# A change to a kernel

A Trainium2 kernel in Tile. Each change is traced through the code before it is run; then its result is given, and at the end why.

## The inputs

From the reference program:

~~~python
D_MODEL = 2048
BATCH = 1
SEQ = 256
DEPTH = 1
CHUNK = 64
D_BRANCH = D_MODEL // 2
HEAD_DIM = 64
RWKV_HEADS = D_BRANCH // HEAD_DIM
ATTN_HEADS = D_BRANCH // HEAD_DIM
LORA_DECAY = 64
LORA_ICLR = 64
DECAY_SCALE = 0.606531
PAST_CHUNKS = 8
PAST = PAST_CHUNKS * CHUNK
BAND = (PAST_CHUNKS + 1) * CHUNK
REL_CLIP = 256
N_BRANCH = 2
NORM_EPS = 1e-6
GN_EPS = 64e-5
IN_SIZES = (D_BRANCH,) * 8 + (D_MODEL,) * 2
D_IN = sum(IN_SIZES)
kernel_name = "hybrid_rwkv7_chunkattn_gated_block"
_first_inputs = setup_inputs
_narrow_inputs = setup_inputs
~~~

The reference program's inputs, by name, type and shape:

~~~text
x: float32 [1, 256, 2048]
pre_norm_g: float32 [1, 2048]
post_norm_g: float32 [1, 2048]
w_in: float32 [1, 2048, 12288]
mu_rkv: float32 [1, 3, 1024]
mu_wa: float32 [1, 2, 2048]
w0: float32 [1, 1024]
w1: float32 [1, 2048, 64]
w2: float32 [1, 64, 1024]
a0: float32 [1, 1024]
a1: float32 [1, 2048, 64]
a2: float32 [1, 64, 1024]
k_k: float32 [1, 1024]
k_a: float32 [1, 1024]
r_k: float32 [1, 16, 64]
ln_x_g: float32 [1, 1024]
ln_x_b: float32 [1, 1024]
rel_bias: float32 [1, 16, 513]
w_branch_rwkv: float32 [1, 1024, 2048]
w_branch_attn: float32 [1, 1024, 2048]
b_merge: float32 [1, 2, 2048]
w_out: float32 [1, 2048, 2048]
~~~

## The kernel

This version passes the check below.

~~~python
from collections import deque
from contextlib import ExitStack
import concourse.bass as bass
import concourse.tile as tile
from concourse import mybir
from concourse.masks import make_identity
from concourse._compat import with_exitstack
F32 = mybir.dt.float32
F32R = mybir.dt.float32r
AF = mybir.ActivationFunctionType
ALU = mybir.AluOpType
AX = mybir.AxisListType
PSUM = bass.MemoryType.PSUM
DRAM = bass.MemoryType.DRAM
QF = 2
QB = 3
PO = 1000
P = 128
D = 2048
DB = 1024
T = 256
C = 64
KT = D // P
KB = DB // P
DECAY = 0.606531
NORM_EPS = 1e-6
GN_EPS = 64e-5
V_PRE, V_MUW, V_MUA = 0, 16, 32
V_MUR, V_MUK, V_MUV = 48, 56, 64
V_A0, V_KK, V_KA, V_RK, V_LG, V_LB = 72, 80, 88, 96, 104, 112
V_BR, V_BA = 120, 136
NV = 152
O_R, O_K, O_V, O_ZR, O_Q, O_KA, O_VA, O_ZA, O_MR, O_MA = (
    0, 1024, 2048, 3072, 4096, 5120, 6144, 7168, 8192, 10240)
@with_exitstack
def kernel_body(ctx: ExitStack, tc, x, xt, vecs, w_in, wa1, w2, a2, w0, rel, w_br, w_ba, w_out, post_g, out):
    nc = tc.nc
    PE, ACT, DVE, POOL = nc.tensor, nc.scalar, nc.vector, nc.gpsimd
    cp = ctx.enter_context(tc.tile_pool(name="cp", bufs=1))
    st = ctx.enter_context(tc.tile_pool(name="st", bufs=3))
    bg = ctx.enter_context(tc.tile_pool(name="bg", bufs=1))
    tp = ctx.enter_context(tc.tile_pool(name="tp", bufs=2))
    pm = ctx.enter_context(tc.tile_pool(name="pm", bufs=3, space=PSUM))
    ps = ctx.enter_context(tc.tile_pool(name="ps", bufs=5, space=PSUM))
    dr = ctx.enter_context(tc.tile_pool(name="dr", bufs=2, space=DRAM))
    def small(name):
        return ps.tile([P, 512], F32, tag="sm", name=name)
    def col(t, o):
        return t[:, o:o + 1]
    def split(h, l, src):
        ACT.activation(h, src, AF.Copy)
        DVE.tensor_tensor(l, src, h.bitcast(F32), op=ALU.subtract)
    def w_load(src, k0, c0, nm):
        t = st.tile([P, 4, 256], F32, tag="raw", name=f"raw_{nm}", bufs=4)
        nc.sync.dma_start(t, src[k0 * P:(k0 + 4) * P, c0:c0 + 256].rearrange("(k p) c -> p k c", p=P))
        return t
    def chunks(src, ktiles, c0, nm):
        return [lambda g=g: w_load(src, g * 4, c0, f"{nm}{g}") for g in range(ktiles // 4)]
    vt = cp.tile([P, NV], F32, name="vt")
    nc.scalar.dma_start(vt, vecs)
    hth = bg.tile([P, KT, T], F32R, tag="hth", name="hth")
    htl = bg.tile([P, KT, T], F32R, tag="htl", name="htl")
    xT = [bg.tile([P, 8, T], F32, tag=t, name=f"xT_{t}") for t in ("UV", "R")]
    warm = cp.tile([P, 2], F32, name="warm")
    DVE.memset(warm, 1.0)
    ACT.activation(warm[:, 0:1], warm[:, 1:2], AF.Sqrt)
    def first_raw(g):
        def f():
            xg = xT[g // 2][:, (g % 2) * 4:(g % 2) * 4 + 4, :]
            raw = st.tile([P, 4, 256], F32, tag="raw", name=f"raw_first{g}", bufs=4)
            step = 2 if g == 0 else 4
            for k in range(0, 4, step):
                rows = slice((4 * g + k) * P, (4 * g + k + step) * P)
                nc.sync.dma_start(xg[:, k:k + step, :], xt[rows, :].rearrange("(k p) t -> p k t", p=P))
                nc.sync.dma_start(raw[:, k:k + step, :], w_in[rows, O_K:O_K + 256].rearrange("(k p) c -> p k c", p=P))
            for k in range(4):
                kk = 4 * g + k
                ACT.activation(hth[:, kk, :], xg[:, k, :], AF.Copy, scale=col(vt, V_PRE + kk))
                DVE.scalar_tensor_tensor(htl[:, kk, :], xg[:, k, :], col(vt, V_PRE + kk), hth[:, kk, :].bitcast(F32),
                                         op0=ALU.mult, op1=ALU.subtract)
            return raw
        return f
    ident = cp.tile([P, P], F32, name="ident")
    make_identity(nc, ident)
    ones = cp.tile([P, P], F32, name="ones")
    POOL.memset(ones, 1.0)
    onesb = cp.tile([P, P], F32, name="onesb")
    POOL.memset(onesb, 0.0)
    POOL.memset(onesb[0:64, 0:64], 1.0)
    POOL.memset(onesb[64:128, 64:128], 1.0)
    cen = cp.tile([P, P], F32, name="cen")
    DVE.scalar_tensor_tensor(cen, onesb, -1.0 / 64.0, ident, op0=ALU.mult, op1=ALU.add)
    eps = cp.tile([P, 3], F32, name="eps")
    POOL.memset(eps[:, 0:1], NORM_EPS)
    POOL.memset(eps[:, 1:2], GN_EPS)
    POOL.memset(eps[:, 2:3], 4.0 * NORM_EPS)
    cum = cp.tile([P, 2, 65], F32, name="cum")
    POOL.memset(cum, 1.0)
    for c in range(2):
        POOL.affine_select(cum[:, c, :], cum[:, c, :], pattern=[[1, 65]], compare_op=ALU.is_gt, fill=0.0, base=64 * c, channel_multiplier=-1)
    POOL.memset(cum[64:128, 0, :], 0.0)
    POOL.memset(cum[0:64, 1, :], 0.0)
    DVE.tensor_scalar_add(cum[0:32, 0, :], cum[0:32, 0, :], -1.0)
    DVE.tensor_scalar_add(cum[64:96, 1, :], cum[64:96, 1, :], -1.0)
    msk = cp.tile([P, 2, C], F32, name="msk")
    mtmp = tp.tile([P, 2, C], F32, tag="ta", name="mtmp")
    for m, b in ((msk, -1), (mtmp, 63)):
        POOL.memset(m, 1.0)
        POOL.affine_select(m, m, pattern=[[1, 2], [1, C]], compare_op=ALU.is_ge, fill=0.0, base=b, channel_multiplier=-1)
    DVE.tensor_copy(msk[64:128], mtmp[64:128])
    m16 = cp.tile([P, C], F32, name="m16")
    POOL.memset(m16, 0.0)
    mt2 = tp.tile([P, C], F32, tag="ta", name="mt2")
    POOL.memset(mt2, 0.0)
    for t, o in ((m16, 0), (mt2, 64)):
        for b in (0, 32):
            v = t[:, b:b + 16]
            POOL.memset(v, 1.0)
            POOL.affine_select(v, v, pattern=[[0, 16]], compare_op=ALU.is_ge, fill=0.0, base=-(o + b + 16), channel_multiplier=1)
            POOL.affine_select(v, v, pattern=[[0, 16]], compare_op=ALU.is_ge, fill=0.0, base=o + b + 31, channel_multiplier=-1)
    DVE.tensor_copy(m16[64:128], mt2[64:128])
    om = cp.tile([P, 24], F32, name="om")
    DVE.tensor_scalar(om, vt[:, V_MUR:V_MUR + 24], -1.0, 1.0, op0=ALU.mult, op1=ALU.add)
    hv = cp.tile([P, NV], F32, name="hv")
    DVE.tensor_scalar_mul(hv, vt, 0.5)
    side = deque()
    def pump(n):
        while n > 0 and side:
            try:
                next(side[0])
                n -= 1
            except StopIteration:
                side.popleft()
    def drain():
        pump(10 ** 9)
    plan = []
    def product(nm, raws, act, token_major, done=None, quota=1, before=None, load=None):
        plan.append(dict(nm=nm, raws=raws, act=act, tm=token_major, done=done, quota=quota, before=before, load=load))
    def project(nm, c0, done, token_major=False, quota=1, **kw):
        product(nm, chunks(w_in, KT, c0, nm), lambda k: (hth[:, k, :], htl[:, k, :]), token_major, done, quota, **kw)
    def matmuls(acc, q, m, kk, k, wh, wl, first, last):
        act_h, act_l = q["act"](kk)
        ms = slice(m * P, (m + 1) * P)
        if q["tm"]:
            ops = ((act_h[:, ms], wh[:, k, :]), (act_h[:, ms], wl[:, k, :]), (act_l[:, ms], wh[:, k, :]))
        else:
            ops = ((wh[:, k, ms], act_h), (wh[:, k, ms], act_l), (wl[:, k, ms], act_h))
        for n, (a, b) in enumerate(ops):
            PE.matmul(acc[:, m, :], a, b, start=first and n == 0, stop=last and n == 2)
    def run_plan():
        steps = [(q, g) for q in plan for g in range(len(q["raws"]))]
        parts = {}
        def prepare(n):
            q, g = steps[n]
            if g == 0 and q["load"]:
                q["load"]()
            raw = q["raws"][g]()
            last = q is plan[-1] and g == len(q["raws"]) - 1
            if last:
                wh = bg.tile([P, 4, 256], F32R, tag="v", name="wh_last")
                wl = bg.tile([P, 4, 256], F32R, tag="bon", name="wl_last")
            else:
                wh = st.tile([P, 4, 256], F32R, tag="wh", name=f"wh_{q['nm']}{g}")
                wl = st.tile([P, 4, 256], F32R, tag="wl", name=f"wl_{q['nm']}{g}")
            with tc.high_priority(offset=PO):
                split(wh, wl, raw)
            parts[n] = (wh, wl)
        ready = 0
        for n, (q, g) in enumerate(steps):
            while ready < len(steps) and ready <= n + 2:
                prepare(ready)
                ready += 1
            if g == 0:
                if q["before"]:
                    q["before"]()
                acc = pm.tile([P, 2, 256], F32, tag="mm", name=f"acc_{q['nm']}")
            ng = len(q["raws"])
            if q is plan[-1]:
                if g == ng - 1:
                    for m in range(2):
                        for kk in range(4 * ng):
                            matmuls(acc, q, m, kk, kk % 4, *parts[n - ng + 1 + kk // 4], kk == 0, kk == 4 * ng - 1)
                        q["done"](acc, m)
                        if m == 0:
                            acc = pm.tile([P, 2, 256], F32, tag="mm", name="acc_last")
            else:
                for m in range(2):
                    for k in range(4):
                        kk = 4 * g + k
                        matmuls(acc, q, m, kk, k, *parts[n], kk == 0 and m == 0, kk == 4 * ng - 1 and m == 1)
                pump(q["quota"])
                if g == ng - 1 and q["done"]:
                    q["done"](acc)
    rbc = cp.tile([P, T], F32, name="rbc")
    rtok = cp.tile([P, 2], F32, name="rtok")
    xtok = []
    def load_tokens():
        for i in range(2):
            t = bg.tile([P, D], F32, tag=("A", "AB0")[i], name=f"x_{i}")
            nc.sync.dma_start(t, x[i * P:(i + 1) * P, :])
            xtok.append(t)
    def norm_factor():
        pb = small("rb")
        for i in range(2):
            t = xtok[i]
            ssq = cp.tile([P, 4], F32, name=f"ssq{i}")
            for hf in range(2):
                ACT.activation(t[:, hf * 1024:(hf + 1) * 1024], t[:, hf * 1024:(hf + 1) * 1024], AF.Square, accum_out=ssq[:, hf:hf + 1])
            DVE.tensor_tensor(ssq[:, 2:3], ssq[:, 0:1], ssq[:, 1:2], op=ALU.add)
            ACT.activation(ssq[:, 3:4], ssq[:, 2:3], AF.Sqrt, scale=1.0 / D, bias=eps[:, 0:1])
            DVE.reciprocal(rtok[:, i:i + 1], ssq[:, 3:4])
            dg = tp.tile([P, P], F32, tag="ta", name=f"dg{i}")
            DVE.tensor_scalar_mul(dg, ident, rtok[:, i:i + 1])
            PE.matmul(pb[:, i * P:(i + 1) * P], ones, dg, start=True, stop=True)
        ACT.activation(rbc, pb[:, :T], AF.Copy)
    rb2 = rbc.unsqueeze(1).to_broadcast([P, 2, T])
    w2e = bg.tile([65, DB], F32, tag="w2", name="w2e")
    RA = []
    zw = cp.tile([65, T], F32, name="zw")
    za = cp.tile([P, T], F32, name="za")
    POOL.memset(zw[64:65, :], 1.0)
    def lora_raw(g):
        def f():
            wa = tp.tile([P, 4, 2, 64], F32, tag="W", name=f"lw{g}", bufs=2)
            nc.sync.dma_start(wa.rearrange("p k n c -> p k (n c)"), wa1[g * 512:(g + 1) * 512, :].rearrange("(k p) c -> p k c", p=P))
            ab = bg.tile([P, 4, 256], F32, tag=("s", "Y")[g % 2], name=f"lab{g}")
            for n, o in ((0, V_MUW), (1, V_MUA)):
                mu = vt[:, o + 4 * g:o + 4 * g + 4].unsqueeze(2).to_broadcast([P, 4, 64])
                DVE.tensor_tensor(ab[:, :, 128 + 64 * n:192 + 64 * n], wa[:, :, n, :], mu, op=ALU.mult)
            DVE.tensor_tensor(ab[:, :, 0:128].rearrange("p k (n c) -> p k n c", n=2), wa,
                              ab[:, :, 128:256].rearrange("p k (n c) -> p k n c", n=2), op=ALU.subtract)
            return ab
        return f
    def lora_done(acc):
        sh = tp.tile([P, 2, T + 1], F32, tag="xs", name="lsh", bufs=1)
        POOL.memset(sh[:, :, 0:1], 0.0)
        DVE.tensor_tensor(sh[:, :, 1:T + 1], acc, rb2, op=ALU.mult)
        t = tp.tile([P, T], F32, tag="ta", name="lz")
        DVE.tensor_tensor(t[0:64], sh[0:64, 0, 1:T + 1], sh[0:64, 1, 0:T], op=ALU.add)
        DVE.tensor_tensor(za[64:128], sh[64:128, 0, 1:T + 1], sh[64:128, 1, 0:T], op=ALU.add)
        ACT.activation(zw[0:64, :], t[0:64], AF.Tanh)
    yrh = []
    yrl = []
    G = [None, None]
    HS = (slice(0, 64), slice(64, 128))
    SB = [cp.tile([P, 4, 2, C], F32, name=f"SB{i}") for i in range(2)]
    for t in SB:
        POOL.memset(t, 0.0)
    def group_new(g):
        d = {}
        d["AB"] = [bg.tile([P, 2, 4, 4, C], F32, tag=(("AB0", "AB1"), ("yrl", "yrh"))[g][q], name=f"AB{g}{q}") for q in range(2)]
        d["A"] = bg.tile([P, 2, 4, 4, 2, C], F32, tag="A", name=f"A{g}")
        d["UV"] = bg.tile([P, 2, 4, 4, C], F32, tag="UV", name=f"UV{g}")
        for h in range(2):
            POOL.memset(d["UV"][HS[h], h], 0.0)
        d["v"] = bg.tile([P, 4, T], F32, tag="v", name=f"v{g}")
        d["bon"] = bg.tile([P, 4, T], F32, tag="bon", name=f"bon{g}")
        d["f"] = bg.tile([P, 4, 4], F32, tag="f", name=f"f{g}", bufs=2)
        d["s"] = bg.tile([P, 2, 512], F32, tag="s", name=f"s{g}")
        d["k"], d["r"] = {}, {}
        return d
    def group_decay(g):
        d = G[g]
        for i in range(2):
            p = small(f"lw{g}{i}")
            PE.matmul(p, zw[0:65, i * P:(i + 1) * P], w2e[0:65, g * 512:(g + 1) * 512], start=True, stop=True)
            ACT.activation(d["s"][:, i, :], p, AF.Tanh, scale=0.5)
            DVE.tensor_scalar(d["s"][:, i, :], d["s"][:, i, :], 0.5, 0.5, op0=ALU.mult, op1=ALU.add)
            yield
    def duo_front(j0):
        g = j0 // 4
        d = G[g]
        q0 = j0 % 4
        qs = slice(q0, q0 + 2)
        k, r = d["k"][q0], d["r"][q0]
        AB, A, v, UV = d["AB"][q0 // 2], d["A"], d["v"], d["UV"]
        def ab(n, hs=slice(0, P)):
            return AB[hs, :, :, n, :].rearrange("p j c t -> p (j c) t")
        def ch(t, hs=slice(0, P)):
            return t[hs].rearrange("p j (c t) -> p (j c) t", c=4)
        sq = tp.tile([P, 2, T], F32, tag="kk", name=f"sq{j0}")
        pn = small(f"pn{j0}")
        for m in range(2):
            ACT.activation(sq[:, m, :], k[:, m, :], AF.Square, scale=col(vt, V_KK + j0 + m))
            PE.matmul(pn[:, m * T:(m + 1) * T], onesb, sq[:, m, :], start=True, stop=True)
        rn = tp.tile([P, 2, T], F32, tag="rn", name=f"rn{j0}", bufs=1)
        ACT.activation(rn.rearrange("p m t -> p (m t)"), pn, AF.Sqrt)
        yield
        pp = tp.tile([P, 8, 65], F32, tag="pp", name=f"pp{j0}")
        iv = tp.tile([P, 8, C], F32, tag="iv", name=f"iv{j0}", bufs=1)
        ta = tp.tile([P, 2, T], F32, tag="ta", name=f"ta{j0}")
        for m in range(2):
            pc = small(f"pc{j0}{m}")
            for i in range(2):
                PE.matmul(pc[:, i * 130:(i + 1) * 130], d["s"][:, i, (q0 + m) * P:(q0 + m + 1) * P],
                          cum.rearrange("p c t -> p (c t)"), start=True, stop=True)
            pcv = pc[:, 0:260].rearrange("p (c t) -> p c t", c=4)
            ACT.activation(pp[:, 4 * m:4 * m + 4, :], pcv, AF.Exp, scale=-DECAY)
            ACT.activation(iv[:, 4 * m:4 * m + 4, :], pcv[:, :, 1:65], AF.Exp, scale=DECAY)
            pa = small(f"pa{j0}{m}")
            PE.matmul(pa[:, :T], RA[0][64:128, DB + (j0 + m) * P:DB + (j0 + m + 1) * P], za[64:128, :], start=True, stop=True)
            ACT.activation(ta[:, m, :], pa[:, :T], AF.Tanh, scale=0.5, bias=col(hv, V_A0 + j0 + m))
            yield
        for m in range(2):
            DVE.tensor_scalar_max(rn[:, m, :], rn[:, m, :], 1e-12)
            DVE.reciprocal(rn[:, m, :], rn[:, m, :])
            yield
        fr = tp.tile([P, 8], F32, tag="fr", name=f"fr{j0}")
        DVE.reciprocal(fr, pp[:, :, 0])
        frv = fr.rearrange("p (m c) -> p m c", m=2)
        ppv = pp.rearrange("p (m c) t -> p m c t", m=2)
        DVE.tensor_tensor(d["f"][:, qs, 0:3], frv[:, :, 1:4], ppv[:, :, 0:3, 64], op=ALU.mult)
        DVE.tensor_tensor(ab(1), ch(r), pp[:, :, 1:65], op=ALU.mult)
        yield
        kk = tp.tile([P, 2, T], F32, tag="kk", name=f"kk{j0}")
        for m in range(2):
            DVE.scalar_tensor_tensor(kk[:, m, :], k[:, m, :], col(vt, V_KK + j0 + m), rn[:, m, :], op0=ALU.mult, op1=ALU.mult)
        DVE.scalar_tensor_tensor(ab(0), ch(kk), -1.0, pp[:, :, 0:64], op0=ALU.mult, op1=ALU.mult)
        yield
        DVE.scalar_tensor_tensor(kk, ta, 1.0, kk, op0=ALU.add, op1=ALU.mult)
        for h in range(2):
            DVE.scalar_tensor_tensor(ab(2 + h, HS[h]), ch(kk, HS[h]), 0.5, iv[HS[h]], op0=ALU.mult, op1=ALU.mult)
        yield
        for m in range(2):
            DVE.tensor_scalar(ta[:, m, :], ta[:, m, :], 1.0, col(hv, V_KA + j0 + m), op0=ALU.subtract, op1=ALU.mult)
        DVE.scalar_tensor_tensor(k, ta, 1.0, k, op0=ALU.add, op1=ALU.mult)
        for h in range(2):
            DVE.tensor_tensor(ab(3 - h, HS[h]), ch(k, HS[h]), iv[HS[h]], op=ALU.mult)
        yield
        pb = small(f"pb{j0}")
        for m in range(2):
            DVE.scalar_tensor_tensor(r[:, m, :], r[:, m, :], col(vt, V_RK + j0 + m), k[:, m, :], op0=ALU.mult, op1=ALU.mult)
            PE.matmul(pb[:, m * T:(m + 1) * T], onesb, r[:, m, :], start=True, stop=True)
        DVE.tensor_tensor(d["bon"][:, qs, :], pb.rearrange("p (m t) -> p m t", m=2), v[:, qs, :], op=ALU.mult)
        yield
        for m in range(2):
            jj = q0 + m
            pv = small(f"pv{j0}{m}")
            for c in range(4):
                for h in range(2):
                    PE.matmul(pv[HS[1 - h], c * C:(c + 1) * C], v[:, jj, c * C:(c + 1) * C], cen[:, HS[h]], start=True, stop=True)
            ACT.activation(UV[64:128, 0, jj].rearrange("p c v -> p (c v)"), pv[64:128, 0:256], AF.Copy)
            ACT.activation(UV[0:64, 1, jj].rearrange("p c v -> p (c v)"), pv[0:64, 0:256], AF.Copy)
            yield
            pA = [small(f"pA{j0}{m}{h}") for h in range(2)]
            for c in range(4):
                for h in range(2):
                    PE.matmul(pA[h][:, c * P:(c + 1) * P], AB[HS[h], m, c, 2:4, :].rearrange("p a t -> p (a t)"),
                              AB[HS[h], m, c, 0:2, :].rearrange("p a t -> p (a t)"), start=True, stop=True)
            for h in range(2):
                DVE.tensor_tensor(A[:, h, jj], pA[h].rearrange("p (c a t) -> p c a t", c=4, a=2),
                                  msk.unsqueeze(1).to_broadcast([P, 4, 2, C]), op=ALU.mult)
            yield
    def group_back(g):
        d = G[g]
        AB, A, UV = d["AB"], d["A"], d["UV"]
        Au = A.rearrange("p h j c a t -> p h (j c) a t")
        nb = dr.tile([2, 4, 16, 16, 16], F32, tag="nb", name=f"nb{g}")
        rb = dr.tile([2, 4, 16, 16, 16], F32, tag="rb", name=f"rb{g}")
        for h in range(2):
            for b in range(4):
                p0 = 64 * h + 16 * b
                nc.scalar.dma_start(nb[h, b].rearrange("u i j -> i u j"), Au[p0:p0 + 16, h, :, 0, 16 * b:16 * b + 16])
        N = tp.tile([P, 16, 16], F32, tag="Z2", name=f"N{g}", bufs=3)
        nc.scalar.dma_start(N.rearrange("p i j -> p (i j)"), nb.rearrange("h b u i j -> (h b u) (i j)"))
        S = tp.tile([P, 16, 16], F32, tag="Z2", name=f"S{g}", bufs=3)
        pr = tp.tile([P, 256], F32, tag="kk", name=f"pr{g}")
        POOL.memset(S, 0.0)
        POOL.memset(S.rearrange("p i j -> p (i j)")[:, 0:256:17], 1.0)
        R = RA[0][:, 0:DB].rearrange("p (u t) -> p u t", u=16)
        POOL.memset(R, 0.0)
        yield
        for i in range(14, -1, -1):
            n = 15 - i
            pv = pr[:, :n * n].rearrange("p (m j) -> p m j", m=n)
            DVE.tensor_tensor(pv, S[:, i + 1:16, i + 1:16].rearrange("p j m -> p m j"),
                              N[:, i, i + 1:16].unsqueeze(1).to_broadcast([P, n, n]), op=ALU.mult)
            DVE.tensor_reduce(S[:, i, i + 1:16], pv, axis=AX.X, op=ALU.add)
            if i % 5 == 0:
                yield
        nc.scalar.dma_start(rb.rearrange("h b u i j -> (h b u) (i j)"), S.rearrange("p i j -> p (i j)"))
        for h in range(2):
            for b in range(4):
                p0 = 64 * h + 16 * b
                nc.scalar.dma_start(R[p0:p0 + 16, :, 16 * b:16 * b + 16], rb[h, b].rearrange("u i j -> i u j"))
        yield
        Rq = [R[:, q * 8:q * 8 + 8, :] for q in range(2)]
        A2, B2 = [slice(64 * h, 64 * h + 32) for h in range(2)], [slice(64 * h + 32, 64 * h + 64) for h in range(2)]
        p1, p2, p3, p4, Zt, Z2 = ([None, None] for _ in range(6))
        for q in range(2):
            Tj = tp.tile([P, 8, C], F32, tag="pp", name=f"T{g}{q}")
            DVE.transpose(Tj.rearrange("p u t -> p (u t)"), Rq[q].rearrange("p u t -> p (u t)"))
            p1[q] = small(f"z{g}{q}")
            for u in range(8):
                for h in range(2):
                    PE.matmul(p1[q][HS[h], u * C:(u + 1) * C], Au[HS[h], h, q * 8 + u, 0, :], Tj[HS[h], u, :], start=True, stop=True)
        yield
        for q in range(2):
            Zt[q] = tp.tile([P, 8, C], F32, tag="W", name=f"Z{g}{q}", bufs=2)
            DVE.tensor_tensor(Zt[q], p1[q].rearrange("p (u t) -> p u t", u=8), m16.unsqueeze(1).to_broadcast([P, 8, C]), op=ALU.mult)
            p2[q] = small(f"xx{g}{q}")
            for u in range(8):
                for h in range(2):
                    PE.matmul(p2[q][HS[h], u * C:(u + 1) * C], Zt[q][HS[h], u, :], Rq[q][HS[h], u, :], start=True, stop=True)
        yield
        for q in range(2):
            DVE.tensor_tensor(Rq[q], p2[q].rearrange("p (u t) -> p u t", u=8), Rq[q], op=ALU.add)
            T2 = tp.tile([P, 8, 32], F32, tag="Z2", name=f"T2{g}{q}", bufs=3)
            DVE.transpose(T2, Rq[q][:, :, 0:32])
            p3[q] = small(f"z2{g}{q}")
            for u in range(8):
                for h in range(2):
                    PE.matmul(p3[q][B2[h], u * 32:(u + 1) * 32], Au[A2[h], h, q * 8 + u, 0, 32:64], T2[A2[h], u, :], start=True, stop=True)
        yield
        for q in range(2):
            Z2 = tp.tile([P, 8, 32], F32, tag="Z2", name=f"Z2{g}{q}", bufs=3)
            ACT.activation(Z2[32:64].rearrange("p u t -> p (u t)"), p3[q][32:64, 0:256], AF.Copy)
            DVE.tensor_copy(Z2[96:128].rearrange("p u t -> p (u t)"), p3[q][96:128, 0:256])
            p4[q] = small(f"x2{g}{q}")
            for u in range(8):
                for h in range(2):
                    PE.matmul(p4[q][A2[h], u * 32:(u + 1) * 32], Z2[B2[h], u, :], Rq[q][B2[h], u, 32:64], start=True, stop=True)
        yield
        for q in range(2):
            ACT.activation(Rq[q][0:32, :, 32:64], p4[q][0:32, 0:256].rearrange("p (u t) -> p u t", u=8), AF.Copy)
            DVE.tensor_copy(Rq[q][64:96, :, 32:64], p4[q][64:96, 0:256].rearrange("p (u t) -> p u t", u=8))
        yield
        Y = bg.tile([P, 4, 4, C], F32, tag=("Y", "v")[g], name=f"Y{g}")
        d["Y"] = Y
        S0 = S1 = None
        for c in range(4):
            pw = small(f"pw{g}{c}")
            for jj in range(4):
                for h in range(2):
                    PE.matmul(pw[HS[h], jj * C:(jj + 1) * C], A[:, h, jj, c, 0, :], UV[:, h, jj, c, :], start=jj == 0, stop=jj == 3 and not c)
            for jj in range(4):
                for h in range(2):
                    if c:
                        PE.matmul(pw[HS[h], jj * C:(jj + 1) * C], AB[jj // 2][:, jj % 2, c, 0, :], S0[:, jj, h, :], start=False, stop=jj == 3)
            W = tp.tile([P, 4, C], F32, tag="W", name=f"W{g}{c}", bufs=2)
            ACT.activation(W.rearrange("p j t -> p (j t)"), pw[:, 0:256], AF.Copy)
            if c < 3:
                BT = tp.tile([P, 4, P], F32, tag="BT", name=f"BT{g}{c}")
                pt = small(f"pt{g}{c}")
                for jj in range(4):
                    PE.transpose(pt[:, jj * P:(jj + 1) * P], AB[jj // 2][:, jj % 2, c, 2:4, :].rearrange("p a t -> p (a t)"), ident)
                ACT.activation(BT.rearrange("p j t -> p (j t)"), pt, AF.Copy)
            pu = small(f"pu{g}{c}")
            for jj in range(4):
                for h in range(2):
                    PE.matmul(pu[HS[h], jj * C:(jj + 1) * C], R[HS[h], jj * 4 + c, :], W[HS[h], jj, :], start=True, stop=True)
            puv = pu[:, 0:256].rearrange("p (j t) -> p j t", j=4)
            DVE.tensor_copy(UV[HS[0], 0, :, c], puv[HS[0]])
            ACT.activation(UV[HS[1], 1, :, c], puv[HS[1]], AF.Copy)
            yield
            py = small(f"py{g}{c}")
            for jj in range(4):
                for h in range(2):
                    if c:
                        PE.matmul(py[HS[h], jj * C:(jj + 1) * C], S0[:, jj, h, :], AB[jj // 2][:, jj % 2, c, 1, :], start=jj == 0, stop=False)
            if c < 3:
                pg = small(f"pg{g}{c}")
                for jj in range(4):
                    for h in range(2):
                        PE.matmul(pg[HS[h], jj * C:(jj + 1) * C], BT[:, jj, HS[h]], UV[:, h, jj, c, :], start=True, stop=True)
            for jj in range(4):
                for h in range(2):
                    PE.matmul(py[HS[h], jj * C:(jj + 1) * C], UV[:, h, jj, c, :], A[:, h, jj, c, 1, :], start=jj == 0 and not c, stop=jj == 3)
            if c < 3:
                S1 = SB[c % 2]
                pgv = pg[:, 0:256].rearrange("p (j t) -> p j t", j=4)
                for h in range(2):
                    fb = d["f"][HS[h], :, c].unsqueeze(2).to_broadcast([C, 4, C])
                    src = pgv[HS[h]]
                    if c:
                        DVE.tensor_tensor(S0[HS[h], :, h, :], src, S0[HS[h], :, h, :], op=ALU.add)
                        src = S0[HS[h], :, h, :]
                    DVE.tensor_tensor(S1[HS[h], :, h, :], src, fb, op=ALU.mult)
            ACT.activation(Y[:, :, c, :], py[:, 0:256].rearrange("p (j t) -> p j t", j=4), AF.Copy)
            S0 = S1
            yield
        Yf = Y.rearrange("p j c t -> p j (c t)")
        for q in range(2):
            sq = tp.tile([P, 2, T], F32, tag="kk", name=f"ysq{g}{q}")
            ACT.activation(sq, Yf[:, 2 * q:2 * q + 2, :], AF.Square, scale=0.125)
            pvr = small(f"pvr{g}{q}")
            for m in range(2):
                PE.matmul(pvr[:, m * T:(m + 1) * T], onesb, sq[:, m, :], start=True, stop=True)
            rs = tp.tile([P, 2, T], F32, tag=("rn", "iv")[q], name=f"rs{g}{q}", bufs=1)
            ACT.activation(rs.rearrange("p m t -> p (m t)"), pvr, AF.Sqrt, bias=eps[:, 1:2])
            d[f"rs{q}"] = rs
        yield
        for q in range(2):
            for m in range(2):
                jj = 2 * q + m
                j = 4 * g + jj
                rs = d[f"rs{q}"][:, m, :]
                DVE.reciprocal(rs, rs)
                DVE.scalar_tensor_tensor(Yf[:, jj, :], Yf[:, jj, :], col(vt, V_LG + j), rs, op0=ALU.mult, op1=ALU.mult)
                yield
                DVE.scalar_tensor_tensor(Yf[:, jj, :], Yf[:, jj, :], col(vt, V_LB + j), d["bon"][:, jj, :], op0=ALU.add, op1=ALU.add)
                yield
    def rkv(j0, what):
        g = j0 // 4
        d = G[g]
        q0 = j0 % 4
        def done(acc):
            nmk = "rkv"[what]
            xs = tp.tile([P, 2, T + 1], F32, tag="xs", name=f"xs{nmk}{j0}", bufs=1)
            POOL.memset(xs[:, :, 0:1], 0.0)
            DVE.tensor_tensor(xs[:, :, 1:T + 1], acc, rb2, op=ALU.mult)
            if what == 2:
                dst = d["v"][:, q0:q0 + 2, :]
            else:
                dst = tp.tile([P, 2, T], F32, tag=nmk, name=f"{nmk}{j0}")
                d[nmk][q0] = dst
            for m in range(2):
                j = j0 + m
                ACT.activation(dst[:, m, :], xs[:, m, 1:T + 1], AF.Copy, scale=col(om, 8 * what + j))
                DVE.scalar_tensor_tensor(dst[:, m, :], xs[:, m, 0:T], col(vt, V_MUR + 8 * what + j), dst[:, m, :], op0=ALU.mult, op1=ALU.add)
            if what == 2:
                side.append(duo_front(j0))
        return done
    kept = []
    def start_rwkv():
        norm_factor()
        nc.sync.dma_start(w2e[0:64, :], w2)
        nc.sync.dma_start(w2e[64:65, :], w0)
        nc.sync.dma_start(RA[0][64:128, DB:2 * DB], a2)
    def get_RA():
        RA.append(bg.tile([P, 2 * DB], F32, tag="R", name="RA"))
        G[0] = group_new(0)
    def r0_done(acc):
        get_RA()
        start_rwkv()
        rkv(0, 1)(kept[0])
        rkv(0, 0)(acc)
    product("k0", [first_raw(q) for q in range(4)], lambda k: (hth[:, k, :], htl[:, k, :]), False, kept.append)
    project("r0", O_R, r0_done)
    project("v0", O_V, lambda acc: rkv(0, 2)(acc), load=load_tokens)
    def lora_end(acc):
        lora_done(acc)
        side.insert(0, group_decay(0))
    product("lora", [lora_raw(q) for q in range(4)], lambda k: (hth[:, k, :], htl[:, k, :]), False, lora_end, 0)
    def project_rkv(j0):
        def fresh():
            if j0 == 4:
                G[1] = group_new(1)
                side.append(group_decay(1))
        def v_done(acc):
            rkv(j0, 2)(acc)
            if j0 % 4 == 2:
                side.append(group_back(j0 // 4))
        project(f"k{j0}", O_K + j0 * P, lambda acc: rkv(j0, 1)(acc), quota=QF, before=fresh)
        project(f"r{j0}", O_R + j0 * P, lambda acc: rkv(j0, 0)(acc), quota=QF)
        project(f"v{j0}", O_V + j0 * P, v_done, quota=QF)
    def z_gate(acc, nm, tag):
        z = tp.tile([P, 2, T], F32, tag=tag, name=f"z{nm}")
        DVE.tensor_tensor(z, acc, rb2, op=ALU.mult)
        th = tp.tile([P, 2, T], F32, tag="kk", name=f"th{nm}")
        ACT.activation(th, z, AF.Tanh, scale=0.5)
        DVE.scalar_tensor_tensor(z, th, 1.0, z, op0=ALU.add, op1=ALU.mult)
        return z
    def project_zr(j0):
        def done(acc):
            z = z_gate(acc, f"r{j0}", "pp")
            y = G[j0 // 4]["Y"].rearrange("p j c t -> p j (c t)")[:, j0 % 4:j0 % 4 + 2, :]
            DVE.scalar_tensor_tensor(z, y, 0.5, z, op0=ALU.mult, op1=ALU.mult)
            split(yrh[j0 // 4][:, j0 % 4:j0 % 4 + 2, :], yrl[0][:, j0:j0 + 2, :], z)
        project(f"zr{j0}", O_ZR + j0 * P, done, quota=QB, before=drain if j0 == 4 else None)
    va = []
    def project_va(n):
        def done(acc):
            ACT.activation(va[0][:, n * 256:(n + 1) * 256], acc[:, 0, :], AF.Copy, scale=rtok[:, 0:1])
            DVE.tensor_scalar_mul(va[1][:, n * 256:(n + 1) * 256], acc[:, 1, :], rtok[:, 1:2])
        def first_va():
            t = bg.tile([P, 2, DB], F32, tag="AB0", name="va")
            va.extend((t[:, 0, :], t[:, 1, :]))
        project(f"va{n}", O_VA + n * 256, done, token_major=True, quota=QB, before=None if n else first_va)
    ya = []
    def attend(j0, q, k, z):
        E = bg.tile([P, 4, T], F32, tag=("Y", "bon")[j0 // 2 % 2], name=f"E{j0}")
        nc.scalar.dma_start(E, bass.AP(rel.tensor, 2 * j0 * 513 + 129, [[1, P], [513, 4], [1, T]]))
        POOL.memset(E[0:64, :, 0:64], -1e30)
        yield
        for m in range(2):
            j = j0 + m
            pS = [small(f"pS{j}{h}") for h in range(2)]
            for h in range(2):
                PE.matmul(pS[h][:, 0:128], q[HS[h], m, 0:128], k[HS[h], m, 0:128], start=True, stop=True)
            for h in range(2):
                PE.matmul(pS[h][:, 128:384], q[HS[h], m, 128:256], k[HS[h], m, :], start=True, stop=True)
            S = att[0][:, 2 * m:2 * m + 2, :]
            mx = tp.tile([P, 4, 3], F32, tag="mx", name=f"mx{j}")
            for h in range(2):
                DVE.tensor_tensor(S[:, h, 0:128], pS[h][:, 0:128], E[:, 2 * m + h, 0:128][:, ::-1], op=ALU.add)
                DVE.tensor_tensor(S[:, h, 128:384], pS[h][:, 128:384], E[:, 2 * m + h, :][:, ::-1], op=ALU.add)
            for n, cs in enumerate((slice(0, 128), slice(128, 384))):
                DVE.tensor_reduce(mx[:, 2 * n:2 * n + 2, 0], S[:, :, cs], axis=AX.X, op=ALU.max, negate=True)
            yield
            for n, cs in enumerate((slice(0, 128), slice(128, 384))):
                for h in range(2):
                    ACT.activation(S[:, h, cs], S[:, h, cs], AF.Exp, bias=mx[:, 2 * n + h, 0:1], accum_out=mx[:, 2 * n + h, 1:2])
            DVE.reciprocal(mx[:, :, 2], mx[:, :, 1])
            for n, cs in enumerate((slice(0, 128), slice(128, 384))):
                for h in range(2):
                    DVE.tensor_scalar_mul(S[:, h, cs], S[:, h, cs], mx[:, 2 * n + h, 2:3])
            yield
            Pt = []
            for h in range(2):
                pT = small(f"pT{j}{h}")
                for b in range(3):
                    PE.transpose(pT[:, b * P:(b + 1) * P], S[:, h, b * P:(b + 1) * P], ident)
                t = att[1][:, 2 * m + h, :]
                ACT.activation(t, pT[:, 0:384], AF.Copy)
                Pt.append(t)
            po = small(f"po{j}")
            for h in range(2):
                vc = slice((2 * j + h) * C, (2 * j + h + 1) * C)
                PE.matmul(po[HS[h], 0:256], va[0][:, vc], Pt[h][:, 0:256], start=True, stop=False)
            for h in range(2):
                vc = slice((2 * j + h) * C, (2 * j + h + 1) * C)
                PE.matmul(po[HS[h], 128:256], va[1][:, vc], Pt[h][:, 256:384], start=False, stop=True)
            yg = tp.tile([P, T], F32, tag="rn", name=f"ya{j}", bufs=1)
            DVE.scalar_tensor_tensor(yg, po[:, :T], 0.5, z[:, m, :], op0=ALU.mult, op1=ALU.mult)
            split(ya[0][:, j, :], ya[1][:, j, :], yg)
            yield
    tiles = {j0: {} for j0 in range(0, 8, 2)}
    def project_qk(j0):
        t = tiles[j0]
        def alloc():
            t["q"] = tp.tile([P, 2, T], F32, tag="k", name=f"q{j0}")
            t["k"] = tp.tile([P, 2, T], F32, tag="r", name=f"ak{j0}")
        project(f"q{j0}", O_Q + j0 * P, lambda acc: DVE.scalar_tensor_tensor(t["q"], acc, 0.125, rb2, op0=ALU.mult, op1=ALU.mult), quota=QB, before=alloc)
        project(f"ak{j0}", O_KA + j0 * P, lambda acc: DVE.tensor_tensor(t["k"], acc, rb2, op=ALU.mult), quota=QB)
    def project_za(j0):
        t = tiles[j0]
        def z_done(acc):
            later.append(attend(j0, t["q"], t["k"], z_gate(acc, f"a{j0}", "BT")))
            if ya:
                side.extend(later)
                later.clear()
        project(f"za{j0}", O_ZA + j0 * P, z_done, quota=QB)
    later = []
    att = None
    def start_att():
        nonlocal att
        drain()
        att = [bg.tile([P, 4, 384], F32, tag=t, name=f"att_{t}") for t in ("yrl", "yrh")]
        ya.extend(bg.tile([P, KB, T], F32R, tag=t, name=f"ya_{t}") for t in ("UV", "R"))
        side.extend(later)
        later.clear()
    def start_zr():
        yrh.extend(bg.tile([P, 4, T], F32R, tag=t, name=f"yrh_{t}") for t in ("w2", "s"))
        yrl.append(bg.tile([P, KB, T], F32R, tag="AB1", name="yrl"))
    project_rkv(2)
    project_rkv(4)
    project_rkv(6)
    project_qk(0)
    project_qk(2)
    for n in range(4):
        project_va(n)
    project_zr(0)
    plan[-1]["before"] = start_zr
    project_zr(2)
    project_za(0)
    project_zr(4)
    plan[-1]["before"] = start_att
    project_zr(6)
    project_za(2)
    for j0 in (4, 6):
        project_qk(j0)
        project_za(j0)
    mg = []
    def start_merge():
        drain()
        mg.append(bg.tile([P, KT, T], F32R, tag="A", name="mgh"))
        mg.extend(bg.tile([P, KB, T], F32R, tag=t, name=f"mgl_{t}") for t in ("AB0", "yrl"))
    for c in range(8):
        ts = {}
        def dm(w, o, c=c, ts=ts):
            def f(acc):
                t = tp.tile([P, 2, T], F32, tag=("W", "BT")[w], name=f"g{w}{c}", bufs=2)
                DVE.tensor_tensor(t, acc, rb2, op=ALU.mult)
                for m in range(2):
                    ACT.activation(t[:, m, :], t[:, m, :], AF.Tanh, scale=0.5, bias=col(hv, o + 2 * c + m))
                ts[w] = t
            return f
        def du(w, c=c, ts=ts):
            def f(acc):
                DVE.scalar_tensor_tensor(ts[w], ts[w], 1.0, acc, op0=ALU.add, op1=ALU.mult)
                if w:
                    DVE.tensor_tensor(ts[0], ts[0], ts[1], op=ALU.add)
                    split(mg[0][:, 2 * c:2 * c + 2, :], mg[1 + c // 4][:, 2 * (c % 4):2 * (c % 4) + 2, :], ts[0])
            return f
        project(f"mr{c}", O_MR + c * 256, dm(0, V_BR), before=None if c else start_merge)
        project(f"ma{c}", O_MA + c * 256, dm(1, V_BA))
        product(f"ur{c}", chunks(w_br, KB, c * 256, f"ur{c}"), lambda k: (yrh[k // 4][:, k % 4, :], yrl[0][:, k, :]), False, du(0))
        product(f"ua{c}", chunks(w_ba, KB, c * 256, f"ua{c}"), lambda k: (ya[0][:, k, :], ya[1][:, k, :]), False, du(1))
    fin = {}
    def start_out():
        fin["x"] = [bg.tile([P, D], F32, tag=t, name=f"xr_{t}") for t in ("yrh", "AB1")]
        fin["og"] = bg.tile([P, 2, D], F32, tag="hth", name="og")
        fin["gb"] = bg.tile([P, D], F32, tag="UV", name="gb")
        fin["so"] = cp.tile([P, 2, 8], F32, name="so")
        fin["sv"] = cp.tile([P, 2, 3], F32, name="sv")
        nc.scalar.dma_start(fin["gb"], post_g.partition_broadcast(P))
        for i in range(2):
            nc.scalar.dma_start(fin["x"][i], x[i * P:(i + 1) * P, :])
    def out_part(acc, n, i):
        cs = slice(n * 256, (n + 1) * 256)
        jk = tp.tile([P, T], F32, tag="ta", name=f"jk{n}{i}")
        ACT.activation(jk, acc[:, i, :], AF.Square, accum_out=fin["so"][:, i, n:n + 1])
        DVE.tensor_tensor(fin["og"][:, i, cs], acc[:, i, :], fin["gb"][:, cs], op=ALU.mult)
    def out_last(acc, i):
        out_part(acc, 7, i)
        sv, og, xr = fin["sv"][:, i, :], fin["og"], fin["x"][i]
        DVE.tensor_reduce(sv[:, 0:1], fin["so"][:, i, :], axis=AX.X, op=ALU.add)
        ACT.activation(sv[:, 1:2], sv[:, 0:1], AF.Sqrt, scale=1.0 / D, bias=eps[:, 2:3])
        DVE.reciprocal(sv[:, 2:3], sv[:, 1:2])
        for q in range(4):
            cs = slice(q * 512, (q + 1) * 512)
            if q == 1 and i == 1:
                ACT.activation(og[:, i, cs], og[:, i, cs], AF.Copy, scale=sv[:, 2:3])
                POOL.tensor_tensor(xr[:, cs], og[:, i, cs], xr[:, cs], op=ALU.add)
            else:
                DVE.scalar_tensor_tensor(xr[:, cs], og[:, i, cs], sv[:, 2:3], xr[:, cs], op0=ALU.mult, op1=ALU.add)
            (nc.sync, nc.scalar)[q % 2].dma_start(out[i * P:(i + 1) * P, cs], xr[:, cs])
    for n in range(8):
        def done(acc, n=n):
            for i in range(2):
                out_part(acc, n, i)
            if n == 6:
                ACT.activation(warm[:, 0:1], warm[:, 1:2], AF.Sqrt)
        product(f"o{n}", chunks(w_out, KT, n * 256, f"o{n}"), lambda k: (mg[0][:, k, :], mg[1 + k // 8][:, k % 8, :]), True, done if n < 7 else out_last,
                before=None if n else start_out)
    run_plan()
def kernel(**inputs):
    import numpy as np
    import concourse.bacc as bacc
    from concourse.bass_utils import run_bass_kernel_spmd
    a = {k: np.ascontiguousarray(v) for k, v in inputs.items()}
    def cols(v):
        return v.reshape(-1, P).T
    mu = a["mu_rkv"][0]
    vecs = np.ascontiguousarray(np.concatenate([
        cols(a["pre_norm_g"][0]), cols(a["mu_wa"][0, 0]), cols(a["mu_wa"][0, 1]),
        cols(mu[0]), cols(mu[1]), cols(mu[2]),
        cols(a["a0"][0]), cols(a["k_k"][0]), cols(a["k_a"][0]), cols(a["r_k"][0]),
        cols(a["ln_x_g"][0]), cols(a["ln_x_b"][0]),
        cols(a["b_merge"][0, 0]), cols(a["b_merge"][0, 1])], axis=1))
    arrays = {
        "x": a["x"][0], "xt": np.ascontiguousarray(a["x"][0].T), "vecs": vecs, "w_in": a["w_in"][0], "wa1": np.concatenate([a["w1"][0], a["a1"][0]], axis=1),
        "w2": a["w2"][0], "a2": a["a2"][0], "w0": a["w0"], "rel": a["rel_bias"][0],
        "w_br": a["w_branch_rwkv"][0], "w_ba": a["w_branch_attn"][0], "w_out": a["w_out"][0],
        "post_g": a["post_norm_g"][0],
    }
    nc = bacc.Bacc("TRN2", target_bir_lowering=False, num_devices=1)
    args, ins = [], {}
    for n, v in arrays.items():
        ins[n + "_d"] = v
        args.append(nc.dram_tensor(n + "_d", v.shape, F32, kind="ExternalInput").ap())
    out = nc.dram_tensor("out_d", (T, D), F32, kind="ExternalOutput").ap()
    with tile.TileContext(nc, schedule_with_timeline_sim=True) as tc:
        kernel_body(tc, *args, out)
    r = run_bass_kernel_spmd(nc, [ins], core_ids=[0])
    return r.results[0]["out_d"].reshape(1, T, D)
~~~

## The check

Each version is built for the chip and then run in the instruction-level simulator with its race detector on. The run must end, and the outputs must be finite and agree with the reference within bounds. A version can fail by a data race, a semaphore race, a deadlock, NaN or inf, wrong values, a read of memory that it has not written, or a refusal by the build. The simulator fills memory that was never written with NaN and refuses most reads of bytes that still belong to an earlier tile. Tile gives a tile its slot at its first write; tiles of one tag take their slots in the order in which the code first writes them, while other ready work may be reordered; a deadlock over slots is found when the kernel is built.

## Change 1, to the kernel above

~~~diff
--- before.py
+++ after.py
@@ -13,8 +13,10 @@
 PSUM = bass.MemoryType.PSUM
 DRAM = bass.MemoryType.DRAM
 QF = 2
-QB = 3
-PO = 1000
+QB = 2
+BQ = 1
+BD = 1
+PO = 0
 P = 128
 D = 2048
 DB = 1024
@@ -123,16 +125,24 @@
     DVE.tensor_scalar(om, vt[:, V_MUR:V_MUR + 24], -1.0, 1.0, op0=ALU.mult, op1=ALU.add)
     hv = cp.tile([P, NV], F32, name="hv")
     DVE.tensor_scalar_mul(hv, vt, 0.5)
-    side = deque()
-    def pump(n):
-        while n > 0 and side:
+    side, back = deque(), deque()
+    def step(d, n):
+        while n > 0 and d:
             try:
-                next(side[0])
+                next(d[0])
                 n -= 1
             except StopIteration:
-                side.popleft()
+                d.popleft()
+    def pump(n):
+        nonlocal turn
+        turn += 1
+        step(side, n)
+        if turn % BD == 0:
+            step(back, BQ)
     def drain():
-        pump(10 ** 9)
+        step(side, 10 ** 9)
+        step(back, 10 ** 9)
+    turn = 0
     plan = []
     def product(nm, raws, act, token_major, done=None, quota=1, before=None, load=None):
         plan.append(dict(nm=nm, raws=raws, act=act, tm=token_major, done=done, quota=quota, before=before, load=load))
@@ -550,7 +560,7 @@
         def v_done(acc):
             rkv(j0, 2)(acc)
             if j0 % 4 == 2:
-                side.append(group_back(j0 // 4))
+                back.append(group_back(j0 // 4))
         project(f"k{j0}", O_K + j0 * P, lambda acc: rkv(j0, 1)(acc), quota=QF, before=fresh)
         project(f"r{j0}", O_R + j0 * P, lambda acc: rkv(j0, 0)(acc), quota=QF)
         project(f"v{j0}", O_V + j0 * P, v_done, quota=QF)
@@ -638,7 +648,7 @@
         def z_done(acc):
             later.append(attend(j0, t["q"], t["k"], z_gate(acc, f"a{j0}", "BT")))
             if ya:
-                side.extend(later)
+                back.extend(later)
                 later.clear()
         project(f"za{j0}", O_ZA + j0 * P, z_done, quota=QB)
     later = []
@@ -648,7 +658,7 @@
         drain()
         att = [bg.tile([P, 4, 384], F32, tag=t, name=f"att_{t}") for t in ("yrl", "yrh")]
         ya.extend(bg.tile([P, KB, T], F32R, tag=t, name=f"ya_{t}") for t in ("UV", "R"))
-        side.extend(later)
+        back.extend(later)
         later.clear()
     def start_zr():
         yrh.extend(bg.tile([P, 4, T], F32R, tag=t, name=f"yrh_{t}") for t in ("w2", "s"))
~~~

### Trace

1. The diff, in order.
   - `QB` goes from 3 to 2. `BQ = 1` and `BD = 1` are new. `PO` goes from 1000 to 0, so the splits get no priority offset.
   - `side` becomes two deques, `side` and `back`. `step(d, n)` is the old loop on a chosen deque. `pump(n)` increments `turn`, steps `side` n times, then steps `back` `BQ` times.
   - `drain` empties `side`, then `back`.
   - `group_back(j0 // 4)` is appended to `back`. It touches, among others, tiles A, UV, AB, bon, f, Y, SB, R in RA, the DRAM tiles nb and rb, and tags Z2, kk, pp, W, BT, rn, iv and sm.
   - `attend` generators go to `back` in `z_done` and in `start_att`.

2. Names. `turn = 0` is assigned in `tile_block_kernel`, so `nonlocal turn` binds, and it is set before `run_plan()` calls `pump`. The local `step = 2 if g == 0 else 4` in `first_raw` lives in its own function and does not shadow the new `step`. `turn % BD` with `BD = 1` is always 0, so `back` is stepped once in every pump. The names close.

3. `PO = 0` and `QB = 2`. The first is an ordering preference in `tc.high_priority(offset=PO)`; dependencies are still tracked. The second only slows the later pumps, and `drain` in `start_att` and `start_merge` still empties both deques. Nothing fails here.

4. Order inside the old single queue. At the end of v2, `rkv(j0, 2)(acc)` executes `side.append(duo_front(j0))` for j0 = 2, and the next line appended `group_back(0)` to the same FIFO. `group_back(0)` therefore could not emit anything until `duo_front(2)` had ended. Question: does any other line preserve that order with two deques?

5. Count `duo_front` resumes. Its yields are 1 after `rn`, 2 in the `pc`/`pa` loop, 2 in the reciprocal loop, then one each after `ab(1)`, `ab(0)`, `ab(2 + h)`, `ab(3 - h)` and `bon`, which makes 10. Then come 2 per m in the last loop, 14 in all. The write `DVE.tensor_tensor(A[:, h, jj], pA[h]...)` is in resume 12 for m = 0 and resume 14 for m = 1.

6. State when v2 finishes. After lora, `side` holds `group_decay(0)` (2 yields) and `duo_front(0)` (14 yields). The lora product has quota 0, and `back` is empty then. k2, r2 and v2 each have 4 steps at `QF = 2`, 24 resumes against 16 needed. So `duo_front(0)` is exhausted, and A0 has jj = 0 and 1 written. `done` runs after the pump in the same step, so after v2 `side` is [`duo_front(2)`] and `back` is [`group_back(0)`], both unstarted.

7. The next trip is k4, g = 0. `fresh` makes group 1 and appends `group_decay(1)` to `side`. Then `pump(2)` runs:
   - `step(side, 2)`: resumes 1 and 2 of `duo_front(2)`, which are sq, pn, rn, then pc, pp, iv, pa for m = 0. No A write.
   - `step(back, 1)`: `group_back(0)` from its top to its first yield.

   That first stretch emits `nc.scalar.dma_start(nb[h, b].rearrange("u i j -> i u j"), Au[p0:p0 + 16, h, :, 0, 16 * b:16 * b + 16])` for all h and b. `Au` merges (j c), so the `:` covers u = 0..15, which is jj = 0..3. The entries u = 8..15 are jj = 2 and 3.

8. Who writes those bytes before the read? A0 is written only at `A[:, h, jj]` in `duo_front`; `group_new` zeroes UV, not A. For jj = 2 the write is resume 12, emitted in the sixth pump after v2; for jj = 3 it is resume 14, in the seventh. The DMA comes in the first. Tile tracks dependencies in the order in which the code issues accesses, so the later writes become write-after-read on this DMA, not its producers. The order question of step 4 closes against the change.

9. What the bytes hold. A is 2·4·4·2·64 = 4096 fp32, 16 KiB per partition, tag "A", bufs 1. The earlier holder is `x_0` with 2048 fp32, 8 KiB. For h = 0, jj = 2 and 3 lie at elements 1024 to 2047, bytes left by `x_0`. For h = 1 they lie at 3072 to 4095, which `x_0` did not cover. The first kind belongs to an earlier tile; the second has not been written by any printed line. Both are reads that the simulator refuses or fills with NaN. No scheduling closes this, because the generator order is fixed by Python.

10. Could the build refuse over slots earlier? The two generators now share tags.
    - kk has 2 slots: sq of `duo_front(2)`, then `pr`, then kk. The third waits for sq, whose last reader is the `pn` matmul. Closed.
    - `group_back(0)` takes about 28 resumes, one per pump. `duo_front(4)` starts at pump 13. Its `bon` write at pump 17 waits for the last reads of bon0, at about pump 27, so `pb4` holds one of the 5 sm slots.
    - At pump 18, `pv40`, `pA400` and `pA401` may wait for UV0 and A0. That makes four slots, and the `py` of chunk c = 3, which releases UV0 and A0, still has the fifth.
    - rn with 1 slot: `rs` of group 0, at pump 19, follows `rn4`, last read at resume 7, about pump 16. Closed.

    The margin is thin, but no cycle shows in this count.

11. Group 1 repeats the fault: after v6, `group_back(1)` again starts beside `duo_front(6)`, with A1 for jj = 2 and 3 unwritten. For `attend`, `start_att` drains before att and `ya` are made, and the generators touch only tiles that are complete by then. That move is harmless.

12. Weighing. The certain fault is the nb DMA of `group_back(0)`, reading the A0 half that `duo_front(2)` has not yet written. It is met at the first pump after v2 on every schedule. NaN downstream would be a consequence of the same read, and a slot deadlock at build is only a small possibility. The forecast is a failure by reading unwritten or foreign bytes.

Verdict before the run: it reads memory that it has not written, or goes out of bounds (chance of passing: 3 in 100).

### Result

The version read memory that it had not written, or went out of bounds.

~~~text
RuntimeError: Attempt to read data for sbuf tensor A0_446 (id: 66) accessed memory that's potentially conflicting with
  - x_0_379 (line 209, id: 55)
~~~

## Trying a fix

Steps 8 and 9 found this: A0_446 (id 66) is A0, whose jj = 2 and 3 are unwritten at the nb DMA, and x_0_379 (id 55) is the earlier tag-A holder. The repair starts `group_back` when the group's second `duo_front` ends, paced to release UV0 and A0 in time.

~~~diff
--- before.py
+++ after.py
@@ -15,5 +15,5 @@
 QF = 2
 QB = 2
-BQ = 1
+BQ = 2
 BD = 1
 PO = 0
@@ -362,4 +362,6 @@
                                   msk.unsqueeze(1).to_broadcast([P, 4, 2, C]), op=ALU.mult)
             yield
+        if q0 == 2:
+            back.append(group_back(g))
     def group_back(g):
         d = G[g]
@@ -560,6 +562,4 @@
         def v_done(acc):
             rkv(j0, 2)(acc)
-            if j0 % 4 == 2:
-                back.append(group_back(j0 // 4))
         project(f"k{j0}", O_K + j0 * P, lambda acc: rkv(j0, 1)(acc), quota=QF, before=fresh)
         project(f"r{j0}", O_R + j0 * P, lambda acc: rkv(j0, 0)(acc), quota=QF)
~~~

All four jj of A precede the DMA. `group_back(0)` now starts at pump 8. With `BQ = 1`, `pb4`, `pv40`, `pA400`, `pA401` and `pv41` fill five sm slots by pump 19, before chunk 3's `py` at pump 25: a deadlock. With `BQ = 2` that `py` comes at pump 16, before `pv40` at 18; only `pb4` waits, until bon0 ends at 21. rn and iv follow in order. A pass is likely; an uncounted slot cycle is the risk. Chance of passing: 85 in 100.

The patched version passed the check.

The run confirms that appending `group_back` at the end of `duo_front`, with `BQ = 2`, passes the check; the patched version was not run on a chip. It cures the fault in both groups, since `duo_front(6)` queues `group_back(1)`. It gives up the overlap of `group_back` with the same group's last `duo_front`, and the change's pace of one resume per pump, also for `attend`. No run tested `BQ = 1` with the append, so the forecast deadlock is not proven.

## Why change 1 failed

The rule is code order: Tile derives a dependency from accesses already issued, so a later write cannot feed an earlier read. In the passing kernel one FIFO, `side`, kept `group_back` behind the `duo_front` that completes A. The patch puts that order back by an append after the last yield. A chip would be harmed too: the code shows the DMA copying leftovers for half the heads' blocks into N, from which S and R are computed.

The trace in hindsight. Step 8 decided it, resting on the recount of step 5, and both hold. Step 9's arithmetic holds and predicted `x_0` by name.

The slot deadlock weighed in step 10 is settled for the failing version: it would be found when the kernel is built, and the build ended. With `group_back(0)` queued later the count is a new one, and the patched version passed with `BQ = 2`.

Step 11's repeat in group 1 was not reached; the recount puts its DMA at pump 28, with `duo_front(6)` at resume 8, so it stands.

To carry over. When one FIFO of generators is split into several, list each producer and consumer pair that only the queue order kept apart, and count resumes to see whether any read of the consumer is now emitted before the write that makes the bytes it reads. After moving a start, count the slots again.
